# A change to a kernel

A Trainium2 kernel in Tile. Each change is traced through the code before it is run; then its result is given, and at the end why.

## The inputs

From the reference program:

~~~python
D_MODEL = 2048
BATCH = 1
SEQ = 512
DEPTH = 1
POOL_WINDOWS = (2, 4, 8, 16)
N_POOL_GROUPS = len(POOL_WINDOWS)
POOL_GROUP_WIDTH = D_MODEL // 8
POOL_WIDTH = N_POOL_GROUPS * POOL_GROUP_WIDTH
HEAD_DIM = 128
N_HEADS = D_MODEL // (2 * HEAD_DIM)
ATTN_WIDTH = N_HEADS * HEAD_DIM
Q_BLOCK = 128
N_BRANCHES = 2
BRANCH_WIDTH = POOL_WIDTH
IN_WIDTH = POOL_WIDTH + 3 * ATTN_WIDTH + N_HEADS
N_EXPERTS = 16
N_EXPERT_GROUPS = 4
EXPERTS_PER_GROUP = N_EXPERTS // N_EXPERT_GROUPS
TOP_K = 2
D_EXPERT = D_MODEL // 2
DISPATCH_BLOCK = 128
N_MOD = 6
EPS = 1e-6
kernel_name = "hybrid_pool_fox_grouped_moe_adaln"
_drawn_inputs = setup_inputs
def setup_inputs(seed: int = 0) -> dict:
    key = jax.random.key(seed)
    ks = jax.random.split(key, 20)
    nrm = jax.random.normal
    D = D_MODEL
    return {
        "x": nrm(ks[0], (BATCH, SEQ, D), jnp.float32),
        "c": nrm(ks[1], (BATCH, D), jnp.float32),
        "w_ada": nrm(ks[2], (DEPTH, D, N_MOD * D), jnp.float32) * (0.5 * D ** -0.5),
        "b_ada": 0.01 * nrm(ks[3], (DEPTH, N_MOD * D), jnp.float32),
        "norm_mix": 1.0 + 0.1 * nrm(ks[4], (DEPTH, D), jnp.float32),
        "norm_moe": 1.0 + 0.1 * nrm(ks[5], (DEPTH, D), jnp.float32),
        "w_in": nrm(ks[6], (DEPTH, D, IN_WIDTH), jnp.float32) * D ** -0.5,
        "b_forget": 3.0 + 0.5 * nrm(ks[7], (DEPTH, N_HEADS), jnp.float32),
        "w_pool": nrm(ks[8], (DEPTH, N_POOL_GROUPS, POOL_GROUP_WIDTH, POOL_GROUP_WIDTH), jnp.float32) * POOL_GROUP_WIDTH ** -0.5,
        "pool_scale": 1.0 + 0.1 * nrm(ks[9], (DEPTH, POOL_WIDTH), jnp.float32),
        "w_branch": nrm(ks[10], (DEPTH, N_BRANCHES, BRANCH_WIDTH, D), jnp.float32) * BRANCH_WIDTH ** -0.5,
        "w_gate": nrm(ks[11], (DEPTH, D, N_BRANCHES * D), jnp.float32) * D ** -0.5,
        "b_gate": 0.01 * nrm(ks[12], (DEPTH, N_BRANCHES * D), jnp.float32),
        "w_out": nrm(ks[13], (DEPTH, D, D), jnp.float32) * D ** -0.5,
        "w_router": nrm(ks[14], (D, N_EXPERTS), jnp.float32) * D ** -0.5,
        "b_router": 0.01 * nrm(ks[15], (N_EXPERTS,), jnp.float32),
        "w_exp_gate": nrm(ks[16], (DEPTH, N_EXPERTS, D, D_EXPERT), jnp.float32) * D ** -0.5,
        "w_exp_up": nrm(ks[17], (DEPTH, N_EXPERTS, D, D_EXPERT), jnp.float32) * D ** -0.5,
        "w_exp_down": nrm(ks[18], (DEPTH, N_EXPERTS, D_EXPERT, D), jnp.float32) * D_EXPERT ** -0.5,
        "norm_final": 1.0 + 0.1 * nrm(ks[19], (D,), jnp.float32),
    }
def setup_inputs(seed=0):
    import zlib
    import numpy as np
    out = dict(_drawn_inputs(seed))
    spreads = {}
    factors = {'b_ada': 2.71, 'b_gate': 46.703, 'pool_scale': 2.769}
    for name, (base, spread) in spreads.items():
        noise = np.random.default_rng([zlib.crc32(name.encode()), seed]).standard_normal(out[name].shape)
        drawn = base * np.exp(spread * noise) if base else spread * noise
        out[name] = __import__('jax').numpy.asarray(drawn.astype(out[name].dtype))
    for name, factor in factors.items():
        out[name] = (out[name] * factor).astype(out[name].dtype)
    return out
~~~

## The kernel

This version passes the check below. Parts that the changes do not touch are left out, as marked.

~~~python
import math
from contextlib import ExitStack
import concourse.bass as bass
import concourse.tile as tile
from concourse import mybir
from concourse._compat import with_exitstack
from concourse.masks import make_identity
F32 = mybir.dt.float32
F32R = mybir.dt.float32r
BF16 = mybir.dt.bfloat16
I32 = mybir.dt.int32
AF = mybir.ActivationFunctionType
ALU = mybir.AluOpType
AX = mybir.AxisListType
PSUM = bass.MemoryType.PSUM
P = 128
D = 2048
T = 512
NB = T // P
KD = D // P
H = 8
E = 16
FE = 1024
IN_W = 4104
MOD_W = 6 * D
EPS = 1e-6
BIG = 1e30
class Raw:
    def __init__(self, load, users):
# ... lines 30 to 36 stand in the diff
    waiting, late = [], []
    def products():
# ... lines 39 to 44 stand in the diff
        while nl < n:
            r = items[nl].raw
            if r is not None and r.tile is None:
                if held == bufs:
                    break
                r.tile = r.load()
                held += 1
            nl += 1
        if it.split:
            it.split()
        if it.raw is not None:
            it.raw.users -= 1
            held -= it.raw.users == 0
        if it.mm:
            waiting.append(it)
            if len(waiting) > split_ahead:
                products()
    while waiting:
        products()
    while late:
        late.pop(0)()
@with_exitstack
def trunk_kernel(ctx: ExitStack, tc: tile.TileContext, x, c, w_ada, b_ada, norm_mix, norm_moe, w_in,
                 b_forget, w_pool, pool_scale, w_branch, w_gate, b_gate, w_out, w_router, b_router,
                 w_exp_gate, w_exp_up, w_exp_down, norm_final, out, dbg=None):
    nc = tc.nc
    pe, act, dve, gp, sp = nc.tensor, nc.scalar, nc.vector, nc.gpsimd, nc.sync
    ctx.enter_context(tc.manual_schedule())
    x2d = x.rearrange("b t d -> (b t) d")
    out2d = out.rearrange("b t d -> (b t) d")
    wada = w_ada.rearrange("l k m -> (l k) m")
    win = w_in.rearrange("l k m -> (l k) m")
    wgate = w_gate.rearrange("l k m -> (l k) m")
    wout = w_out.rearrange("l k m -> (l k) m")
    zrows = tc.dram_tile([T, D], F32, name="zrows")
    acc = tc.dram_tile([T + P, D], F32, name="acc")
    modd = tc.dram_tile([2, KD, P], F32, name="modd")
    glob = ctx.enter_context(tc.tile_pool(name="glob", bufs=1, side="left"))
    ident = glob.tile([P, P], F32, name="ident")
    make_identity(nc, ident)
    ones = glob.tile([P, P], F32, name="ones")
    dve.memset(ones, 1.0)
    epst = glob.tile([P, 1], F32, name="epst")
    dve.memset(epst, EPS)
    vT = glob.tile([P, 88], F32, name="vT")
    bT = glob.tile([P, 96], F32, name="bT")
    modT = glob.tile([P, 96], F32, name="modT")
    cact = glob.tile([P, KD], F32, name="cact")
    aT = glob.tile([P, KD], F32, name="aT")
    aM = glob.tile([P, KD], F32, name="aM")
    rstd = glob.tile([P, NB], F32, name="rstd")
    ssq2 = glob.tile([P, NB * 8], F32, name="ssq2")
    wr = glob.tile([P, KD, E], F32, name="wr")
    act.dma_start(wr, w_router.rearrange("(k p) e -> p k e", p=P))
    cntw = glob.tile([P, 64], F32, name="cntw")
    gp.iota(cntw, pattern=[[0, 4], [1, 16]], base=1, channel_multiplier=0, allow_small_or_imprecise_dtypes=True)
    dve.reciprocal(cntw, cntw)
    for g in range(4):
        dve.tensor_scalar(cntw[:, g * 16:(g + 1) * 16], cntw[:, g * 16:(g + 1) * 16], float(2 << g), None,
                          op0=ALU.mult)
    brow = glob.tile([P, E], F32, name="brow")
    act.dma_start(brow, bass.AP(tensor=b_router.tensor, offset=b_router.offset, ap=[[0, P], [1, E]]))
    prio = glob.tile([P, E], F32, name="prio")
    gp.iota(prio, pattern=[[-1, E]], base=E, channel_multiplier=0, allow_small_or_imprecise_dtypes=True)
    tokid = glob.tile([P, NB], F32, name="tokid")
    gp.iota(tokid, pattern=[[P, NB]], base=0, channel_multiplier=1, allow_small_or_imprecise_dtypes=True)
    slot1 = glob.tile([P, P], F32, name="slot1")
    gp.iota(slot1, pattern=[[1, P]], base=1, channel_multiplier=0, allow_small_or_imprecise_dtypes=True)
    spare = glob.tile([P, 1], F32, name="spare")
    gp.iota(spare, pattern=[[0, 1]], base=T, channel_multiplier=1, allow_small_or_imprecise_dtypes=True)
    nspare = glob.tile([P, 1], F32, name="nspare")
    dve.tensor_scalar(nspare, spare, -1.0, None, op0=ALU.mult)
# ... lines 117 to 119 left out
    gp.memset(striu, 1.0)
    gp.affine_select(striu, striu, pattern=[[1, P]], compare_op=ALU.is_gt, fill=0.0, base=0, channel_multiplier=-1)
# ... lines 122 to 127 left out
    hpool = h_stack.enter_context(tc.tile_pool(name="hpool", bufs=1, side="left"))
    hh = hpool.tile([P, KD, T], F32R, name="hh")
    hl = hpool.tile([P, KD, T], F32R, name="hl")
    ring = {}
    def open_ring(name, raws, splits):
# ... lines 133 to 135 left out
        ring["pool"] = stack.enter_context(tc.tile_pool(name=name, bufs=1, side="left", reuse_waits="tile"))
# ... lines 137 to 139 left out
    psB = ps_stack.enter_context(tc.tile_pool(name="psB", bufs=1, space=PSUM))
    def pair(i):
        return psB.tile([P, 1024], F32, name=f"pp{i}", tag=f"pp{i}")
    def raw_tile():
        return ring["pool"].tile([P, 2048], F32, name="raw", tag="raw", bufs=ring["raws"])
    def split_tiles(raw, n):
# ... lines 146 to 148 left out
        dve.tensor_tensor(lo[:, :n], raw[:, :n], hi[:, :n].bitcast(F32), ALU.subtract)
# ... lines 150 to 155 left out
    apool = a_stack.enter_context(tc.tile_pool(name="apool", bufs=1, side="right"))
# ... lines 157 to 164 left out
    pv = pair(3)
# ... lines 166 to 171 left out
    xnT = apool.tile([P, KD, T], F32, name="xnT")
    sq = apool.tile([P, 1024], F32, name="sq")
    ssq = apool.tile([P, 2 * NB], F32, name="ssq")
    def newton_rstd(r, s, tmp):
        dve.tensor_scalar(s, s, 1.0 / D, EPS, op0=ALU.mult, op1=ALU.add)
# ... lines 177 to 180 left out
        dve.tensor_scalar(tmp, tmp, -0.5, 1.5, op0=ALU.mult, op1=ALU.add)
# ... lines 182 to 190 left out
    for b in range(NB):
        for hf in range(2):
            xh = xt[b][:, hf * 1024:(hf + 1) * 1024]
            dve.tensor_scalar(xh, xh, rstd[:, b:b + 1], None, op0=ALU.mult)
            pt = pair((2 * b + hf) % 3)
# ... lines 196 to 202 left out
    st = {}
    def ada_a_item(g, q):
# ... lines 205 to 212 left out
        raw = Raw(load, 1)
        def split():
# ... lines 215 to 218 left out
            for kk in range(4):
                k = 4 * q + kk
                s = cact[:, k:k + 1]
                if k >= KP:
                    adraw[k] = r[:, kk]
                    continue
                if k == 0 and g == 0:
                    dve.tensor_scalar(a, r[:, kk], s, None, op0=ALU.mult)
                elif k == 0:
                    act.activation(a, r[:, kk], AF.Copy, scale=s)
                else:
                    dve.scalar_tensor_tensor(a, r[:, kk], s, a, op0=ALU.mult, op1=ALU.add)
        return Item(raw, split, None)
    def ada_a_fin1(g):
        def split():
            if g == 0:
                st["accp"] = [pair(3)]
            misc = st["accp"][-1][:, 512:]
            a = adacc.pop(g)
            k0 = 2 * g
            for s in range(2):
                for kk in range(2):
                    i = 2 * s + kk
                    cols = slice(s * GW + kk * P, s * GW + (kk + 1) * P)
                    for k in range(KP, KD):
                        pe.matmul(misc[:, i:i + 1], lhsT=adraw[k][:, cols], rhs=cact[:, k:k + 1],
                                  start=k == KP, stop=False)
                    pe.matmul(misc[:, i:i + 1], lhsT=a[:, cols], rhs=ones[:, 0:1], start=False, stop=True)
# ... lines 247 to 249 left out
            dve.scalar_tensor_tensor(aT[:, k0:k0 + 2], scaleA[:, k0:k0 + 2], 1.0, nmixT[:, k0:k0 + 2],
                                     op0=ALU.add, op1=ALU.mult)
            for k in (k0, k0 + 1):
                h32[k] = apool.tile([P, T], F32, name="h32", tag="h32", bufs=2)
# ... lines 254 to 257 left out
        return Item(None, split, None)
    h32 = {}
    def ada_a_fin2(g):
        def split():
            for k in (2 * g, 2 * g + 1):
                dve.tensor_tensor(hl[:, k, :], h32.pop(k), hh[:, k, :].bitcast(F32), ALU.subtract)
        return Item(None, split, None)
    FIRST = [(0, 0), (1, 0), (0, 1), (1, 1), (0, 2), (1, 2), (0, 3)]
    def win_a_items(g):
# ... lines 267 to 273 left out
        raw = Raw(load, 2)
        def item(kk):
            k = 2 * g + kk
            cell = {}
            def split():
                cell["w"] = split_tiles(raw.tile[:, kk * 1024:(kk + 1) * 1024], 896)
            def mm():
                hi, lo = cell["w"]
                if k == 0:
                    st["accp"] = [pair(0), pair(1), pair(2)] + st["accp"]
                for i, (isk, h) in enumerate(FIRST):
                    o = st["accp"][i // 2][:, (i % 2) * 512:(i % 2) * 512 + 512]
                    w0 = isk * 512 + h * P
                    mm3(o, hi[:, w0:w0 + P], lo[:, w0:w0 + P], hh[:, k, :], hl[:, k, :], k == 0,
                        k == KD - 1)
            return [Item(raw, split), Item(None, mm)]
# ... lines 290 to 315 left out
    ampool = am_stack.enter_context(tc.tile_pool(name="ampool", bufs=1, side="right", reuse_waits="tile"))
    bh = ampool.tile([P, H, T], F32R, name="bh")
    bl = ampool.tile([P, H, T], F32R, name="bl")
    fpool = am_stack.enter_context(tc.tile_pool(name="fpool", bufs=1, side="right", reuse_waits="tile"))
    fa = fpool.tile([P, 8192], F32, name="fa")
    vt = fa[:, 0:4096].rearrange("p (b c) -> p b c", b=NB)
    prob = fa[:, 4096:5376]
    probT = fa[:, 5376:6656]
    lfa, lfb = fa[:, 6656:6688], fa[:, 6688:6720]
    bfrow = fa[:, 6720:6728]
    srow = fa[:, 6728:6744]
    triones = fa[:, 6784:7296]
    merged = fa.rearrange("p (n t) -> p n t", n=KD)
    UP = 16
    UW = T + UP
    fb = fpool.tile([P, 4 * 2 * UW], F32, name="fb")
    uall = fb.rearrange("p (g j t) -> p g j t", g=4, j=2)
    ft_stack = ctx.enter_context(ExitStack())
    ftpool = ft_stack.enter_context(tc.tile_pool(name="ftpool", bufs=1, side="left", reuse_waits="tile"))
    ft2 = ftpool.tile([40, T], F32R, name="ft2")
# ... lines 336 to 338 left out
    gp.memset(triones, 1.0)
    gp.affine_select(triones[:, 0:P], triones[:, 0:P], pattern=[[1, P]], compare_op=ALU.is_ge, fill=0.0,
                     base=0, channel_multiplier=-1)
    gp.memset(cmask, 0.0)
    gp.affine_select(cmask, cmask, pattern=[[-1, P]], compare_op=ALU.is_ge, fill=-BIG, base=0,
                     channel_multiplier=1)
    gp.memset(ft2.bitcast(F32), 0.0)
    gp.memset(nsel.bitcast(F32), 0.0)
    act.dma_start(bfrow, bass.AP(tensor=b_forget.tensor, offset=b_forget.offset, ap=[[0, P], [1, H]]))
    def mixer_consts():
        for p0 in (0, 32):
            act.activation(nsel[p0:p0 + H], ident[p0:p0 + H, p0:p0 + H, None].to_broadcast([H, H, P]),
                           AF.Copy, scale=-1.0)
        dve.tensor_copy(identb, ident)
    def qk_slot(h, isk):
        o = (2 * (h % 4) + isk) * T
        return fb[:, o:o + T]
    def put_qk(h, isk, ps):
        if isk:
            dve.tensor_copy(qk_slot(h, 1), ps)
        else:
            act.activation(qk_slot(h, 0), ps, AF.Copy, scale=1.0 / math.sqrt(P))
    rot = {"ids": [0, 1, 2, 3], "i": 0}
    def next_pair():
        i = rot["ids"][rot["i"] % len(rot["ids"])]
        rot["i"] += 1
        return pair(i)
    def pair_items(w, col0, mh, ml, post, nk=KD, take=None):
        items, cell = [], {}
        for q in range(nk // 8):
# ... lines 369 to 374 left out
            for hf in range(2):
                def split(raw=raw, hf=hf, q=q):
                    cell[q, hf] = split_tiles(raw.tile[:, hf * 1024:(hf + 1) * 1024], 1024)
                def mm(hf=hf, q=q):
# ... lines 379 to 382 left out
                    for j in range(2):
                        for kk in range(4):
                            k = q * 8 + hf * 4 + kk
                            ws = slice(kk * 256 + j * P, kk * 256 + (j + 1) * P)
                            mm3(ps[:, j * T:(j + 1) * T], hi[:, ws], lo[:, ws], mh[:, k, :], ml[:, k, :],
                                k == 0, k == nk - 1)
                items.append(Item(raw, split, mm))
        items[-1].after.append(lambda: post(cell["ps"]))
        return items
    def v_items():
        items = []
        for cg in range(3):
            cell = {}
            c0 = 3072 + 344 * cg
            for q in range(4):
# ... lines 398 to 403 left out
                for hf in range(2):
                    def split(raw=raw, hf=hf, q=q, cell=cell):
                        cell[q, hf] = split_tiles(raw.tile[:, hf * 688:(hf + 1) * 688], 688)
                    def mm(hf=hf, q=q, cell=cell, cg=cg):
# ... lines 408 to 410 left out
                        for b in range(NB):
                            o = cell["ps"][b // 2][:, (b % 2) * 512:(b % 2) * 512 + 344]
                            for kk in range(2):
                                k = q * 4 + hf * 2 + kk
                                ws = slice(kk * 344, (kk + 1) * 344)
                                sh, sl = hh[:, k, b * P:(b + 1) * P], hl[:, k, b * P:(b + 1) * P]
                                pe.matmul(o, lhsT=sh, rhs=hi[:, ws], start=k == 0, stop=False)
                                pe.matmul(o, lhsT=sh, rhs=lo[:, ws], start=False, stop=False)
                                pe.matmul(o, lhsT=sl, rhs=hi[:, ws], start=False, stop=k == KD - 1)
                    items.append(Item(raw, split, mm))
            def post(cell=cell, cg=cg):
                n = min(344, 1024 - 344 * cg)
                for b in range(NB):
                    o = cell["ps"][b // 2][:, (b % 2) * 512:(b % 2) * 512 + 344]
                    act.activation(vt[:, b, 344 * cg:344 * cg + n], o[:, :n], AF.Copy)
                    if cg == 2:
                        dve.tensor_add(lfa[:, b * H:(b + 1) * H], o[:, n:n + H], bfrow)
            items[-1].after.append(post)
        return items
    def forget():
        dve.tensor_scalar(lfb, lfa, -1.0, None, op0=ALU.mult)
        dve.tensor_tensor(lfb, lfa, lfb, ALU.min)
        act.activation(lfb, lfb, AF.Exp)
        act.activation(lfb, lfb, AF.Ln, bias=1.0)
        dve.scalar_tensor_tensor(lfb, lfa, 0.0, lfb, op0=ALU.min, op1=ALU.subtract)
    def forget_sum():
        ps = pair(3)
        f = ps[0:H, 512:1024]
        for b in range(NB):
            pe.matmul(f[:, b * P:], lhsT=lfb[:, b * H:(b + 1) * H], rhs=triones[:, 0:T - b * P],
                      start=b == 0, stop=b == NB - 1)
        act.activation(ft2[0:H, :], f, AF.Copy)
        dve.tensor_tensor(ft2[32:32 + H, :], f, ft2[0:H, :].bitcast(F32), ALU.subtract)
    POFF = [1152, 896, 512, 0]
    def att_scores(h):
        p2, p3 = pair(2), pair(3)
        at = [p2[:, 896:1024], p3[:, 0:256], p2[:, 512:896], p2[:, 0:512]]
        cell = att[h] = {"p2": p2, "p3": p3}
        q, k = qk_slot(h, 0), qk_slot(h, 1)
        for i in (3, 2, 1, 0):
            n = (i + 1) * P
            pe.matmul(at[i], lhsT=q[:, i * P:(i + 1) * P], rhs=k[:, 0:n], start=True, stop=False)
            pe.matmul(at[i], lhsT=nsel[:, h, :], rhs=ft2[:, 0:n], start=False, stop=False)
            pe.matmul(at[i][:, i * P:n], lhsT=identb, rhs=cmask, start=False, stop=True)
        for i in (3, 2, 1, 0):
            n = (i + 1) * P
            nm, sm = srow[:, i:i + 1], srow[:, 4 + i:5 + i]
            pr = prob[:, POFF[i]:POFF[i] + n]
            dve.tensor_reduce(nm, at[i], axis=AX.X, op=ALU.max, negate=True)
            act.activation(pr, at[i], AF.Exp, bias=nm, accum_out=sm)
        dve.reciprocal(srow[:, 8:12], srow[:, 4:8])
        for i in (3, 2, 1, 0):
            pr = prob[:, POFF[i]:POFF[i] + (i + 1) * P]
            dve.tensor_scalar(pr, pr, srow[:, 8 + i:9 + i], None, op0=ALU.mult)
    att = {}
    TOFF = [0, 512, 1024, 896]
    def att_turn(h):
        cell = att[h]
        for i in range(NB):
            for j in range(i + 1):
                o = TOFF[j] + (i - j) * P
                dst = cell["p2"][:, o:o + P] if o < 1024 else cell["p3"][:, o - 1024:o - 1024 + P]
                pe.transpose(dst, prob[:, POFF[i] + j * P:POFF[i] + (j + 1) * P], ident)
        act.activation(probT[:, 0:1024], cell["p2"], AF.Copy)
        dve.tensor_copy(probT[:, 1024:1280], cell["p3"][:, 0:256])
    def att_values(h):
        o = att.pop(h)["p3"][:, 512:1024]
        for j in range(NB):
            pe.matmul(o[:, j * P:], lhsT=vt[:, j, h * P:(h + 1) * P],
# ... lines 480 to 489 stand in the diff
        out_, cell = [], {}
        def load():
            r = raw_tile()
            sp.dma_start(r.rearrange("p (k c) -> p k c", c=P),
                         win[:, 2048 + 384:2048 + 512].rearrange("(k p) c -> p k c", p=P))
            return r
        raw = Raw(load, 2)
        for hf in range(2):
            def split(hf=hf):
                cell[hf] = split_tiles(raw.tile[:, hf * 1024:(hf + 1) * 1024], 1024)
            def mm(hf=hf):
                if hf == 0:
                    cell["ps"] = next_pair()
                hi, lo = cell[hf]
                for kk in range(8):
                    k = hf * 8 + kk
                    ws = slice(kk * P, (kk + 1) * P)
                    mm3(cell["ps"][:, 0:T], hi[:, ws], lo[:, ws], hh[:, k, :], hl[:, k, :], k == 0, k == KD - 1)
            out_.append(Item(raw, split, mm))
        out_[-1].after.append(lambda: put_qk(3, 1, cell["ps"][:, 0:T]))
        return out_
    def put_two(h, isk):
        def post(ps):
            for j in range(2):
                put_qk(h + j, isk, ps[:, j * T:(j + 1) * T])
        return post
    def put_u(g):
        def post(ps):
            dve.memset(uall[:, g, :, 0:UP], 0.0)
            act.activation(uall[:, g, :, UP:], ps.rearrange("p (j t) -> p j t", j=2), AF.Copy)
        return post
    main = k3_items()
    for h in (4, 6):
        for isk in range(2):
            main += pair_items(win, 1024 + 1024 * isk + h * P, hh, hl, put_two(h, isk))
    for g in range(4):
        main += pair_items(win, 256 * g, hh, hl, put_u(g))
    main[0].after.append(forget_sum)
    for h in range(H):
        main[4 * h + 1].after.insert(0, lambda h=h: att_scores(h))
        main[4 * h + 3].after.append(lambda h=h: att_turn(h))
        main[4 * h + 4].after.append(lambda h=h: att_values(h))
# ... lines 532 to 549 stand in the diff
            sp.dma_start(r.rearrange("p (q c) -> p q c", c=256),
                         w_pool.rearrange("l g (k p) c -> p (l g k) c", p=P))
            return r
# ... lines 553 to 565 stand in the diff
            return Item(raw, split)
        return [item(g) for g in range(4)]
    g_stack = ctx.enter_context(ExitStack())
    gp_ = {}
    def open_g():
        ft_stack.close()
        gp_["pool"] = g_stack.enter_context(tc.tile_pool(name="gpool", bufs=1, side="left", reuse_waits="tile"))
    def ada_b_items(vi, hf):
        cell, out_ = {}, []
        c0 = vi * D + hf * 1024
        for q in range(8):
            def load(q=q):
                r = raw_tile()
                sp.dma_start(r.rearrange("p (k c) -> p k c", k=2),
                             wada[q * 256:(q + 1) * 256, c0:c0 + 1024].rearrange("(k p) c -> p k c", p=P))
                return r
            raw = Raw(load, 1)
            def split(q=q, raw=raw):
                if q == 0:
                    cell["a"] = gp_["pool"].tile([P, 1024], F32, name="acc", tag="acc", bufs=2)
                for kk in range(2):
                    k = 2 * q + kk
                    r, s = raw.tile[:, kk * 1024:(kk + 1) * 1024], cact[:, k:k + 1]
                    if k == 0:
                        dve.tensor_scalar(cell["a"], r, s, None, op0=ALU.mult)
                    else:
                        dve.scalar_tensor_tensor(cell["a"], r, s, cell["a"], op0=ALU.mult, op1=ALU.add)
            out_.append(Item(raw, split))
        def fin1():
            cell["ps"] = ps = pair(3)
            for i in range(8):
                pe.matmul(ps[:, i:i + 1], lhsT=cell["a"][:, i * P:(i + 1) * P], rhs=ones[:, 0:1], start=True,
                          stop=True)
        def fin2():
            m = slice(vi * 16 + hf * 8, vi * 16 + hf * 8 + 8)
            dve.tensor_add(modT[:, m], cell["ps"][:, 0:8], bT[:, m])
            if vi == 4 and hf == 1:
                dve.scalar_tensor_tensor(aM, scaleM, 1.0, nmoeT, op0=ALU.add, op1=ALU.mult)
        return out_ + [Item(None, fin1), None, Item(None, fin2)]
    def mod_rows():
        ps = pair(3)
        rows = glob.tile([KD, 2, P], F32, name="modrows")
        pe.transpose(ps[0:KD, 0:P], shiftM, ident)
        pe.transpose(ps[0:KD, P:2 * P], gateM, ident)
        dve.tensor_copy(rows.rearrange("k s p -> k (s p)"), ps[0:KD, 0:2 * P])
        sp.dma_start(modd.rearrange("s k p -> k s p"), rows)
    def branch_items(br, p):
        cell = {}
        def gate_post(ps):
            cell["g"] = g = gp_["pool"].tile([P, 2 * T], F32, name="gS", tag="gS", bufs=2)
            for j in range(2):
                n = br * KD + 2 * p + j
                act.activation(g[:, j * T:(j + 1) * T], ps[:, j * T:(j + 1) * T], AF.Sigmoid,
                               bias=bgateT[:, n:n + 1])
        def y_post(ps):
            m, g = fa[:, p * 2 * T:(p + 1) * 2 * T], cell["g"]
            if br == 1:
                dve.tensor_mul(m, ps, g)
            else:
                dve.tensor_mul(g, ps, g)
                dve.tensor_add(m, m, g)
        return (pair_items(wgate, br * D + p * 256, hh, hl, gate_post),
                pair_items(w_branch[0, br], p * 256, bh, bl, y_post, nk=8))
    def split_merged(n):
        act.activation(hh[:, n, :], merged[:, n, :], AF.Copy)
        dve.tensor_tensor(hl[:, n, :], merged[:, n, :], hh[:, n, :].bitcast(F32), ALU.subtract)
    gates = []
# ... lines 633 to 647 stand in the diff
        for hf in range(2):
            side += ada_b_items(vi, hf)
    side.append(Item(None, mod_rows))
    main[33].after += [open_g, lambda: rot.update(ids=[0, 1], i=0)]
    items += main
    ns = 0
    for i, it in enumerate(gates):
        items.append(it)
        while ns < len(side) and ns < i * len(side) / (len(gates) - 8):
            if side[ns] is not None:
                items.append(side[ns])
            ns += 1
    c_stack = ctx.enter_context(ExitStack())
    b3_stack = ctx.enter_context(ExitStack())
    b3, c_ = {}, {}
    lg_pair = {}
    def open_b3():
        am_stack.close()
        g_stack.close()
        b3["pool"] = b3_stack.enter_context(tc.tile_pool(name="b3pool", bufs=1, side="left", reuse_waits="tile"))
        rot.update(ids=[0, 1], i=0)
        lg_pair["t"] = pair(3)
        c_["pool"] = c_stack.enter_context(tc.tile_pool(name="cpool", bufs=1, side="right", reuse_waits="tile"))
        c_["sh"] = c_["pool"].tile([P, D], F32, name="shrow")
        c_["gm"] = c_["pool"].tile([P, D], F32, name="gmrow")
# ... lines 673 to 688 stand in the diff
        cell = {}
        def x_load():
            cell["xr"] = xr = b3_tile("xr")
            sp.dma_start(xr.rearrange("p (b c) -> p b c", b=NB),
                         x2d[:, p * 256:(p + 1) * 256].rearrange("(b p) c -> p b c", p=P))
        def x_turn():
            ps, xr = pair(2), cell["xr"]
            for j in range(2):
                for b in range(NB):
                    pe.transpose(ps[:, j * T + b * P:j * T + (b + 1) * P],
                                 xr[:, b * 256 + j * P:b * 256 + (j + 1) * P], ident)
            cell["xT"] = xT = b3_tile("xT")
            act.activation(xT, ps, AF.Copy)
        def post(ps):
            cell["x2"], cell["z"] = x2, z = b3_tile("x2"), b3_tile("z")
            for j in range(2):
                n, js = 2 * p + j, slice(j * T, (j + 1) * T)
                dve.scalar_tensor_tensor(x2[:, js], ps[:, js], gateA[:, n:n + 1], cell["xT"][:, js],
                                         op0=ALU.mult, op1=ALU.add)
                act.activation(z[:, js], x2[:, js], AF.Copy, scale=aM[:, n:n + 1])
        def turn(src, ps):
            for b in range(NB):
                for j in range(2):
                    pe.transpose(ps[:, b * 256 + j * P:b * 256 + (j + 1) * P],
                                 src[:, j * T + b * P:j * T + (b + 1) * P], ident)
        def logits():
            lg = lg_pair["t"][:, 512:512 + NB * E]
            for j in range(2):
                k = 2 * p + j
                for b in range(NB):
                    pe.matmul(lg[:, b * E:(b + 1) * E], lhsT=cell["z"][:, j * T + b * P:j * T + (b + 1) * P],
                              rhs=wr[:, k, :], start=k == 0 and b == 0, stop=k == KD - 1,
                              skip_group_check=True)
        def z_turn():
            ps = pair(2)
            turn(cell["z"], ps)
            zt = b3_tile("tok")
            act.activation(zt, ps, AF.Copy)
            sp.dma_start(zrows[:, p * 256:(p + 1) * 256].rearrange("(b p) c -> p b c", p=P),
                         zt.rearrange("p (b c) -> p b c", b=NB))
        def x_out():
            ps = pair(2)
            turn(cell["x2"], ps)
            xt2 = b3_tile("tok")
            dve.tensor_copy(xt2, ps)
            for b in range(NB):
                act.activation(b3_tile("junk", 256), xt2[:, b * 256:(b + 1) * 256], AF.Square,
                               accum_out=ssq2[:, b * 8 + p:b * 8 + p + 1])
            sp.dma_start(acc[0:T, p * 256:(p + 1) * 256].rearrange("(b p) c -> p b c", p=P),
                         xt2.rearrange("p (b c) -> p b c", b=NB))
        it = pair_items(wout, p * 256, hh, hl, post)
        it[2].after.append(x_turn)
        return it, x_load, logits, z_turn, x_out
    outs = [out_items(p) for p in range(8)]
    b3_items = []
    for p in range(8):
        it = outs[p][0]
        if p == 0:
            gates[-1].after += [open_b3, outs[0][1]]
        else:
            it[0].after += [outs[p - 1][2], outs[p - 1][3]]
            it[1].after.append(outs[p - 1][4])
# ... lines 751 to 756 stand in the diff
    wd3 = w_exp_down.rearrange("l e f d -> (l e) f d")
    def craw_tile():
        return c_["pool"].tile([P, 2048], F32, name="craw", tag="craw", bufs=NCR)
    def csplit(raw):
        hi = c_["left"].tile([P, 2048], F32R, name="chi", tag="chi", bufs=LSC + 1)
        lo = c_["left"].tile([P, 2048], F32R, name="clo", tag="clo", bufs=LSC + 1)
        act.activation(hi, raw, AF.Copy)
        dve.tensor_tensor(lo, raw, hi.bitcast(F32), ALU.subtract)
        return hi, lo
    xs, gs, sets = {}, {}, {}
    def cset(e):
        return psC["pool"].tile([P, 2048], F32, name=f"set{e % 2}", tag=f"set{e % 2}")
    def rows3(ps, sh, sl, hi, lo, first, last):
        for n in range(4):
            pe.matmul(ps[:, n * 512:(n + 1) * 512], lhsT=sh, rhs=hi[:, n * 512:(n + 1) * 512], start=first,
                      stop=False)
        for n in range(4):
            pe.matmul(ps[:, n * 512:(n + 1) * 512], lhsT=sh, rhs=lo[:, n * 512:(n + 1) * 512], start=False,
                      stop=False)
        for n in range(4):
            pe.matmul(ps[:, n * 512:(n + 1) * 512], lhsT=sl, rhs=hi[:, n * 512:(n + 1) * 512], start=False,
                      stop=last)
    def gu_item(e, k):
        cell = {}
        def load():
            r = craw_tile()
            sp.dma_start(r[:, 0:FE], wg3[e, k * P:(k + 1) * P, :])
            sp.dma_start(r[:, FE:], wu3[e, k * P:(k + 1) * P, :])
            return r
        raw = Raw(load, 1)
        def split():
            cell["w"] = csplit(raw.tile)
        def mm():
            if k == 0:
                sets[e] = cset(e)
            xh, xl = xs[e]
            rows3(sets[e], xh[:, k, :], xl[:, k, :], *cell.pop("w"), k == 0, k == KD - 1)
        return Item(raw, split, mm)
    def d_item(e, k):
        cell = {}
        def load():
            r = craw_tile()
            sp.dma_start(r, wd3[e, k * P:(k + 1) * P, :])
            return r
        raw = Raw(load, 1)
        def split():
            cell["w"] = csplit(raw.tile)
        def mm():
            if k == 0:
                sets[e] = cset(e)
            gh, gl = gs[e]
            rows3(sets[e], gh[:, k, :], gl[:, k, :], *cell.pop("w"), k == 0, k == 7)
        return Item(raw, split, mm)
    def c_tile(name, shape, dt=F32, bufs=1):
        return c_["left"].tile(shape, dt, name=name, tag=name, bufs=bufs)
    def gather(e):
        g = xs[e] = c_tile("G", [P, D])
        if e < 1:
            gp.memset(g, 0.0)
        gp.indirect_dma_start(out=g, out_offset=None, in_=zrows[:],
                              in_offset=bass.IndirectOffsetOnAxis(ap=r_["dest"][:, e:e + 1], axis=0),
                              bounds_check=T - 1, oob_is_err=False)
    def prep_rows(e):
        hr = c_tile("hrow", [P, D])
        dve.scalar_tensor_tensor(hr, xs[e], r_["rs"][:, e:e + 1], c_["sh"], op0=ALU.mult, op1=ALU.add)
        xs[e] = hr
    def prep_turn(e):
        ps, hr = cset(e), xs[e]
        for k in range(KD):
            pe.transpose(ps[:, k * P:(k + 1) * P], hr[:, k * P:(k + 1) * P], ident)
        xh = c_tile("xh", [P, KD, P], F32R, 2)
        xl = c_tile("xl", [P, KD, P], F32R, 2)
        xs[e] = (xh, xl)
        fh, fl = xh.rearrange("p k s -> p (k s)"), xl.rearrange("p k s -> p (k s)")
        for q in range(4):
            qs = slice(q * 512, (q + 1) * 512)
            act.activation(fh[:, qs], ps[:, qs], AF.Copy)
            dve.tensor_tensor(fl[:, qs], ps[:, qs], fh[:, qs].bitcast(F32), ALU.subtract)
# ... lines 835 to 841 left out
    def glu_turn(e):
        ps, g = cset(e), gs[e]
# ... lines 844 to 848 left out
        for q in range(2):
            qs = slice(q * 512, (q + 1) * 512)
            act.activation(fh[:, qs], ps[:, qs], AF.Copy)
            dve.tensor_tensor(fl[:, qs], ps[:, qs], fh[:, qs].bitcast(F32), ALU.subtract)
    def put_out(e):
        y = c_tile("y", [P, D])
        dve.scalar_tensor_tensor(y, sets[e], r_["w"][:, e:e + 1], c_["gm"], op0=ALU.mult, op1=ALU.mult)
        gp.indirect_dma_start(out=acc[:], out_offset=bass.IndirectOffsetOnAxis(ap=r_["dest"][:, e:e + 1], axis=0),
                              in_=y, in_offset=None, compute_op=ALU.add)
    r_, psC = {}, {}
    gu = {e: [gu_item(e, k) for k in range(KD)] for e in range(E)}
    dn = {e: [d_item(e, k) for k in range(8)] for e in range(E)}
    c_items = gu[0][:]
    for e in range(E):
        nxt = gu.get(e + 1, [])
        c_items += nxt[:LEAD] + dn[e] + nxt[LEAD:]
        gu[e][15].after.append(lambda e=e: glu(e))
        (nxt[LEAD - 2] if nxt else gu[e][15]).after.append(lambda e=e: glu_turn(e))
        dn[e][7].after.append(lambda e=e: put_out(e))
        if e + 1 < E:
            gu[e][LEAD].after.append(lambda e=e: gather(e + 1))
            gu[e][7].after.append(lambda e=e: prep_rows(e + 1))
            gu[e][9].after.append(lambda e=e: prep_turn(e + 1))
    def prefetch(it):
        it.raw.tile = it.raw.load()
    for i in range(NCR):
        b3_items[3 + 4 * i].after.append(lambda i=i: prefetch(c_items[i]))
    items += b3_items
    run_items(items, RB, LSB)
# ... lines 878 to 885 left out
    kept = ctx.enter_context(tc.tile_pool(name="kept", bufs=1, side="left", reuse_waits="tile"))
    cl_stack = ctx.enter_context(ExitStack())
    c_["left"] = cl_stack.enter_context(tc.tile_pool(name="cleft", bufs=1, side="left", reuse_waits="tile"))
    rt_stack = ctx.enter_context(ExitStack())
    rt = rt_stack.enter_context(tc.tile_pool(name="rt", bufs=1, side="left", reuse_waits="tile"))
# ... lines 891 to 895 left out
    def over(t, n):
        return t[:, :, None].to_broadcast([P, t.shape[1], n])
# ... lines 898 to 901 left out
    for b in range(NB):
        bs = slice(b * E, (b + 1) * E)
        dve.scalar_tensor_tensor(lg[:, bs], lg_pair["t"][:, 512 + b * E:512 + (b + 1) * E], rs2[:, b:b + 1], cst,
                                 op0=ALU.mult, op1=ALU.add)
    m4 = rtile("m4", NB)
    dve.tensor_reduce(m4, b_e(lg), axis=AX.X, op=ALU.max)
    dve.tensor_tensor(b_e(lg), b_e(lg), over(m4, E), ALU.subtract)
# ... lines 909 to 912 left out
    dve.tensor_tensor(b_e(pr), b_e(pr), over(t4, E), ALU.mult)
    sel = rtile("sel")
    dve.tensor_tensor(b_e(sel), b_e(pr), brow[:, None, :].to_broadcast([P, NB, E]), ALU.add)
    hi2, lo2 = rtile("hi2", 32), rtile("lo2", 32)
    sv = sel.rearrange("p (g e) -> p g e", e=4)
    hv, lv = hi2.rearrange("p (g e) -> p g e", e=2), lo2.rearrange("p (g e) -> p g e", e=2)
    dve.tensor_tensor(hv, sv[:, :, 0:2], sv[:, :, 2:4], ALU.max)
    dve.tensor_tensor(lv, sv[:, :, 0:2], sv[:, :, 2:4], ALU.min)
    g1, g2 = rtile("g1", 16), rtile("g2", 16)
    dve.tensor_tensor(g2, hv[:, :, 0], hv[:, :, 1], ALU.min)
    dve.tensor_tensor(g1, lv[:, :, 0], lv[:, :, 1], ALU.max)
# ... lines 924 to 926 left out
    def first_best(out_, val, n, prio):
# ... lines 928 to 930 left out
        dve.tensor_tensor(o3, o3, prio[:, None, 0:n].to_broadcast([P, NB, n]), ALU.mult)
# ... lines 932 to 934 left out
    dve.tensor_scalar(g2, g2, -1.0, BIG, op0=ALU.add, op1=ALU.mult)
# ... lines 936 to 938 left out
    dve.scalar_tensor_tensor(sel, o1, -2.0 * BIG, sel, op0=ALU.mult, op1=ALU.add)
# ... lines 940 to 948 left out
    dve.tensor_tensor(vv[:, :, :, 3], b_e(pr), over(t4, E), ALU.mult)
# ... lines 950 to 952 left out
    pp = pair(0)
# ... lines 954 to 958 left out
    dve.scalar_tensor_tensor(posm, pp[:, 0:NBE], 1.0, o1, op0=ALU.add, op1=ALU.mult)
# ... lines 960 to 964 left out
    def tables(e0, n):
        ps = pair(1)
# ... lines 967 to 973 left out
        dve.scalar_tensor_tensor(desf[:, es], tab[:, es, 1], nspare, tab[:, es, 0], op0=ALU.mult, op1=ALU.add)
# ... lines 975 to 983 left out
    dve.tensor_copy(mb3.rearrange("p (b j e) -> p b j e", b=NB, j=3)[:, :, :, 0:E],
                    b_e(mb)[:, :, None, :].to_broadcast([P, NB, 3, E]))
    eid, thr = rtile("eid", P), rtile("thr", P)
    gp.iota(eid, pattern=[[0, P]], base=0, channel_multiplier=1, allow_small_or_imprecise_dtypes=True)
# ... lines 988 to 992 left out
    po = pair(2)
# ... lines 994 to 1000 left out
    dve.scalar_tensor_tensor(place[0:NR], po[0:NR, 512:513], 1.0, full[0:NR], op0=ALU.add, op1=ALU.mult)
    dve.tensor_scalar(oh8[0:NR], slot1[0:NR, 0:8], place[0:NR], None, op0=ALU.is_equal)
    pl = pair(0)
    pe.matmul(pl[:, 0:8], lhsT=eid[0:NR], rhs=oh8[0:NR], start=True, stop=True)
    pe.matmul(pl[:, 8:16], lhsT=thr[0:NR], rhs=oh8[0:NR], start=True, stop=True)
    pe.matmul(pl[:, 16:17], lhsT=ones[0:NR], rhs=full[0:NR], start=True, stop=True)
# ... lines 1007 to 1019 left out
    ov_pool = ov_stack.enter_context(tc.tile_pool(name="ov", bufs=1, side="left", reuse_waits="tile"))
    n_more = nc.values_load(morei[0:1, 16:17], min_val=0, max_val=7)
    with tc.For_i(0, n_more, 1) as i:
# ... lines 1023 to 1028 left out
        dve.tensor_scalar(place4, place4, first, None, op0=ALU.subtract)
        ps = cset(0)
# ... lines 1031 to 1036 left out
        dve.scalar_tensor_tensor(df, tb[:, 1:2], nspare, tb[:, 0:1], op0=ALU.mult, op1=ALU.add)
# ... lines 1038 to 1040 left out
        gp.memset(row, 0.0)
        gp.indirect_dma_start(out=row, out_offset=None, in_=zrows[:], in_offset=idx, bounds_check=T - 1,
                              oob_is_err=False)
        dve.scalar_tensor_tensor(row, row, tb[:, 2:3], c_["sh"], op0=ALU.mult, op1=ALU.add)
        def parts(src, n):
            hi, lo = ov_tile(f"hi{n}", [P, n], F32R), ov_tile(f"lo{n}", [P, n], F32R)
            act.activation(hi, src, AF.Copy)
            dve.tensor_tensor(lo, src, hi.bitcast(F32), ALU.subtract)
            return hi, lo
        def turned(src, n):
            ps = cset(1)
            for k in range(n // P):
                pe.transpose(ps[:, k * P:(k + 1) * P], src[:, k * P:(k + 1) * P], ident)
# ... lines 1054 to 1056 left out
        def weights(srcs):
            raw = ov_tile("raw", [P, 2048])
# ... lines 1059 to 1062 left out
            dve.tensor_tensor(lo, raw, hi.bitcast(F32), ALU.subtract)
            return hi, lo
        xh, xl = parts(turned(row, D), D)
        ps = cset(0)
        for k in range(KD):
            ks = slice(k * P, (k + 1) * P)
            rows3(ps, xh[:, ks], xl[:, ks], *weights([(0, wg3[bass.ds(e, 1), ks, :]), (FE, wu3[bass.ds(e, 1), ks, :])]),
                  k == 0, k == KD - 1)
# ... lines 1071 to 1074 left out
        ps = cset(0)
# ... lines 1076 to 1078 left out
        dve.scalar_tensor_tensor(row, ps, tb[:, 3:4], c_["gm"], op0=ALU.mult, op1=ALU.mult)
        gp.indirect_dma_start(out=acc[:], out_offset=idx, in_=row, in_offset=None, compute_op=ALU.add)
    ov_stack.close()
    c_stack.close()
    fin = ctx.enter_context(tc.tile_pool(name="fin", bufs=1, side="left", reuse_waits="tile"))
    nf = fin.tile([P, D], F32, name="nf")
    sp.dma_start(nf, bass.AP(tensor=norm_final.tensor, offset=norm_final.offset, ap=[[0, P], [1, D]]))
    for b in range(NB):
        t = fin.tile([P, D], F32, name="t", tag="t", bufs=NB)
        sp.dma_start(t, acc[b * P:(b + 1) * P, :])
# ... lines 1089 to 1092 left out
        dve.scalar_tensor_tensor(t, t, r1, nf, op0=ALU.mult, op1=ALU.mult)
# ... lines 1094 to 1097 left out
_OUTS = [((1, T, D), "float32")]
def kernel(**inputs):
# ... lines 1100 to 1104 left out
    for name in _INS:
        a = _np.ascontiguousarray(inputs[name])
        arrays[f"in_{name}_dram"] = a
        args.append(nc.dram_tensor(f"in_{name}_dram", a.shape, mybir.dt.from_np(a.dtype),
                                   kind="ExternalInput").ap())
    for i, (shape, dtype) in enumerate(_OUTS):
        dt = mybir.dt.from_np(_np.dtype(dtype))
        args.append(nc.dram_tensor(f"out_{i}_dram", shape, dt, kind="ExternalOutput").ap())
# ... lines 1113 to 1116 left out
~~~

## The check

Each version is built for the chip and then run in the instruction-level simulator with its race detector on. The run must end, and the outputs must be finite and agree with the reference within bounds. A version can fail by a data race, a semaphore race, a deadlock, NaN or inf, wrong values, a read of memory that it has not written, or a refusal by the build. The simulator fills memory that was never written with NaN and refuses most reads of bytes that still belong to an earlier tile. Tile gives a tile its slot at its first write; tiles of one tag take their slots in the order in which the code first writes them, while other ready work may be reordered; a deadlock over slots is found when the kernel is built.

## Change 1, to the kernel above

~~~diff
--- before.py
+++ after.py
@@ -30,7 +30,7 @@
         self.load, self.users, self.tile = load, users, None
 class Item:
     def __init__(self, raw=None, split=None, mm=None):
-        self.raw, self.split, self.mm, self.after = raw, split, mm, []
+        self.raw, self.split, self.mm, self.before, self.after = raw, split, mm, [], []
 def run_items(items, bufs, split_ahead, held=0):
     n = len(items)
     nl = 0
@@ -39,6 +39,8 @@
         while late:
             late.pop(0)()
         it = waiting.pop(0)
+        for f in it.before:
+            f()
         it.mm()
         late.extend(it.after)
     for it in items:
@@ -480,10 +482,14 @@
                       rhs=probT[:, TOFF[j]:TOFF[j] + T - j * P], start=j == 0, stop=j == NB - 1)
         act.activation(bh[:, h, :], o, AF.Copy)
         dve.tensor_tensor(bl[:, h, :], o, bh[:, h, :].bitcast(F32), ALU.subtract)
-    for i, (isk, h) in enumerate(FIRST):
-        put_qk(h, isk, st["accp"][i // 2][:, (i % 2) * 512:(i % 2) * 512 + 512])
-    mixer_consts()
+    def put_first(pairs):
+        for i, (isk, h) in enumerate(FIRST):
+            if i // 2 in pairs:
+                put_qk(h, isk, st["accp"][i // 2][:, (i % 2) * 512:(i % 2) * 512 + 512])
     items = v_items()
+    items[0].before.append(lambda: put_first((0, 1)))
+    items[1].before.append(lambda: put_first((2, 3)))
+    items[3].after.append(mixer_consts)
     items[-1].after.append(forget)
     items[-1].after.append(lambda: rot.update(ids=[0, 1], i=0))
     def k3_items():
@@ -532,18 +538,21 @@
     def pool_windows(g):
         w = 2 << g
         u = uall[:, g]
-        src = u
-        for lv in range(g + 1):
+        def scratch(lv):
+            o = 6080 + (lv % 2) * 2 * UW
+            return fa[:, o:o + 2 * UW].rearrange("p (j t) -> p j t", j=2)
+        def double(lv):
             sh = 1 << lv
-            o = 6080 + (lv % 2) * 2 * UW
-            dst = fa[:, o:o + 2 * UW].rearrange("p (j t) -> p j t", j=2)
             lo = 2 * sh - 1
+            src, dst = scratch(lv - 1) if lv else u, scratch(lv)
             dve.tensor_add(dst[:, :, lo:], src[:, :, lo:], src[:, :, lo - sh:UW - sh])
-            src = dst
-        dve.tensor_mul(src[:, :, UP:UP + w], src[:, :, UP:UP + w],
-                       cntw[:, None, g * 16:g * 16 + w].to_broadcast([P, 2, w]))
-        dve.scalar_tensor_tensor(u[:, :, UP:], src[:, :, UP:], 1.0 / w, u[:, :, UP:], op0=ALU.mult,
-                                 op1=ALU.subtract)
+        def mean():
+            src = scratch(g)
+            dve.tensor_mul(src[:, :, UP:UP + w], src[:, :, UP:UP + w],
+                           cntw[:, None, g * 16:g * 16 + w].to_broadcast([P, 2, w]))
+            dve.scalar_tensor_tensor(u[:, :, UP:], src[:, :, UP:], 1.0 / w, u[:, :, UP:], op0=ALU.mult,
+                                     op1=ALU.subtract)
+        return [lambda lv=lv: double(lv) for lv in range(g + 1)] + [mean]
     def pool_items():
         def load():
             r = raw_tile()
@@ -553,13 +562,14 @@
         raw = Raw(load, 4)
         def item(g):
             def split():
-                ps = pair(2)
+                ps = pair(2 + g % 2)
                 wp = raw.tile.rearrange("p (g k c) -> p g k c", g=4, k=2)
                 for j in range(2):
+                    for k in range(2):
+                        pe.matmul(ps[:, j * T:(j + 1) * T], lhsT=wp[:, g, k, j * P:(j + 1) * P],
+                                  rhs=uall[:, g, k, UP:], start=k == 0, stop=k == 1)
+                for j in range(2):
                     o, n = ps[:, j * T:(j + 1) * T], 2 * g + j
-                    for k in range(2):
-                        pe.matmul(o, lhsT=wp[:, g, k, j * P:(j + 1) * P], rhs=uall[:, g, k, UP:],
-                                  start=k == 0, stop=k == 1)
                     act.activation(bh[:, n, :], o, AF.Copy, scale=pscT[:, n:n + 1])
                     dve.scalar_tensor_tensor(bl[:, n, :], o, pscT[:, n:n + 1], bh[:, n, :].bitcast(F32),
                                              op0=ALU.mult, op1=ALU.subtract)
@@ -633,15 +643,15 @@
     for br in (1, 0):
         for p in range(8):
             gi, yi = branch_items(br, p)
-            if br == 1 and p == 0:
-                for g in range(4):
-                    gi[g].after.append(lambda g=g: pool_windows(g))
+            if br == 1 and p < 4:
+                for it, f in zip(gi + yi, pool_windows(p)):
+                    it.after.append(f)
             if br == 0 and p == 0:
                 gi = [i for two in zip(gi, pool_items()) for i in two]
             if br == 0 and p == 7:
-                for n in range(14):
-                    gi[-1].after.append(lambda n=n: split_merged(n))
-                yi[-1].after += [lambda: split_merged(14), lambda: split_merged(15)]
+                for n in range(KD):
+                    it = gi[-1] if n < 5 else yi[0] if n < 10 else yi[1]
+                    it.after.append(lambda n=n: split_merged(n))
             gates += gi + yi
     side = []
     for vi in (2, 4, 3, 5):
@@ -673,16 +683,19 @@
         for i, n in enumerate(("sh", "gm")):
             m = modd[i:i + 1].rearrange("s k p -> s (k p)")
             sp.dma_start(c_[n], m.to_broadcast([P, D]))
+        z = b3["pool"].tile([P, 256], F32, name="zero")
+        gp.memset(z, 0.0)
+        act.dma_start(acc[T:T + P, :].rearrange("p (r c) -> p r c", c=256),
+                      z[:, None, :].to_broadcast([P, 8, 256]))
+    def shift_logits():
         w3 = b3["pool"].tile([P, KD, E], F32, name="wshift")
         dve.tensor_tensor(w3, wr, shiftM[:, :, None].to_broadcast([P, KD, E]), ALU.mult)
         wsum = b3["pool"].tile([P, E], F32, name="wsum")
         dve.tensor_reduce(wsum, w3.rearrange("p k e -> p e k"), axis=AX.X, op=ALU.add)
-        pe.matmul(lg_pair["t"][:, 0:E], lhsT=ones, rhs=wsum, start=True, stop=True)
+        b3["wsum"] = wsum
+    def shift_sum():
+        pe.matmul(lg_pair["t"][:, 0:E], lhsT=ones, rhs=b3["wsum"], start=True, stop=True)
         dve.tensor_copy(cst, lg_pair["t"][:, 0:E])
-        z = b3["pool"].tile([P, 256], F32, name="zero")
-        gp.memset(z, 0.0)
-        act.dma_start(acc[T:T + P, :].rearrange("p (r c) -> p r c", c=256),
-                      z[:, None, :].to_broadcast([P, 8, 256]))
     def b3_tile(name, n=1024):
         return b3["pool"].tile([P, n], F32, name=name, tag=name, bufs=1)
     def out_items(p):
@@ -751,6 +764,8 @@
         if p < 7:
             it[3].after.insert(0, outs[p + 1][1])
         b3_items += it
+    b3_items[0].after.append(shift_logits)
+    b3_items[2].after.append(shift_sum)
     NCR, LSC, LEAD = 7, 2, 3
     wg3 = w_exp_gate.rearrange("l e k f -> (l e) k f")
     wu3 = w_exp_up.rearrange("l e k f -> (l e) k f")
~~~

### Trace

1. Hunks in order.
 - `Item` gains `before`, and `products()` runs `it.before` ahead of `it.mm()`.
 - The seven first evacuations (pairs 0 to 3 into `fb`) move into the v phase, on items 0 and 1. `mixer_consts` moves to `items[3].after`.
 - `pool_windows(g)` returns g+2 closures over scratch `fa[6080:8192]` and `uall[:, g]`.
 - The pool item uses `pair(2 + g % 2)` instead of `pair(2)`, so tag `pp3` gains users. Its four matmuls come first, then the evacuations.
 - The window closures spread over gate groups p = 0..3 of `br == 1`. `split_merged` spreads over `gi[-1]`, `yi[0]` and `yi[1]` of the last group.
 - The `zero` tile and its DMA stay in `open_b3`. `shift_logits` and `shift_sum` become hooks on `b3_items[0]` and `b3_items[2]`.

2. `before` hooks: can item 0's matmuls overwrite pairs 0 and 1 before they are evacuated? `rot` is `ids=[0,1,2,3], i=0`, and `next_pair()` is called within the v phase. The lines that take `cell["ps"]` are left out, but the two-tile indexing `cell["ps"][b // 2]` implies two pairs per column group: 0,1 for cg 0, then 2,3, then 0,1. `put_first((0, 1))` covers i = 0..3 and is issued ahead of item 0's mm. `put_first((2, 3))` covers i = 4..6, i.e. `accp[2]` both halves and `accp[3][:, 0:512]`, and is issued ahead of item 1's mm. Pair 2 is retaken at item 8. All seven q/k slots get written, and `k3_items` supplies the eighth. The reads of the old tiles come earlier in the code than the new tiles' first writes.

3. `mixer_consts` writes `nsel` and `identb`. Their first reader is `att_scores(0)` on `main[1].after`, 24 v items later. The zeroing `gp.memset(nsel...)` stands before all items. Writer precedes reader.

4. Window closures by hand. For g = 0 they are double(0) and mean. `double(0)`: sh 1, lo 1, `src = u`, `dst = fa[6080:7136]`; mean reads `scratch(0)`. For g = 3: lo = 1, 3, 7, 15, alternating 6080 and 7136; lv 3 lands at 7136 and mean reads `scratch(3)`, also 7136. Each level reads from `lo - sh` = 0, 1, 3, 7, which is where the level below begins to be valid. `lv=lv` binds per closure, and `w` and `u` belong to each call.

5. Does anything land in the scratch between two closures? `y_post` of group p writes `fa[p*1024:(p+1)*1024]`; groups 0..3 end at 4096. Group 5 (5120..6144) is the first to touch 6080, and the last closure sits on `yi[0]` of p = 3. `probT` (5376..6656) is last read by `att_values(7)` on `main[32]`, before `gates[0].after`. `put_u(3)` is on `main[33].after`, also earlier. The zip has 6 items for at most 5 closures, so none is dropped.

6. `pair(2 + g % 2)`: is `pp3` idle while pool items 1 and 3 run? Other users near those items are `fin1` (`cell["ps"] = ps = pair(3)`, written by PE) and `fin2`, which reads it with `dve.tensor_add(modT[:, m], cell["ps"][:, 0:8], ...)`. These are separate items, with a `None` between them. Both are `Item(None, f)`, so `f` is the split and runs as soon as the item is reached. `Item(raw, split)` for the pool likewise runs at once. Item order therefore decides code order.

7. Counting. `pair_items` gives 4 items at nk 16 and 2 at nk 8, which agrees with `main` having 2 + 16 + 16 = 34 entries and `main[33]` as its last. `gates` = 16 * 6 + 4 = 100, so the divisor is 92. `br == 1` takes indices 0..47. Then gi0 = 48, pool0 = 49, gi1 = 50, pool1 = 51, gi2 = 52, pool2 = 53, gi3 = 54, pool3 = 55. `side` has 8 groups of 11 (8 loads, fin1, None, fin2) plus `mod_rows` = 89.

8. side[k] is placed after the first i with k < i * 89 / 92.
 - k = 41 (group 3 fin1): i > 42.4, so 43. k = 43 (fin2): i > 44.4, so 45. Pool1 at 51 is clear of that pair.
 - Group 4 is k = 44..54. k = 52 (fin1): i > 53.75, so after i = 54. k = 54 (fin2): i > 55.82, so after i = 56.
 - Pool3 is i = 55.
 The sequence is gi3, fin1, pool3, gi of the next slot, fin2. Pool3 has g = 3, so it asks for `pair(3)` between fin1's write and fin2's read.

9. What happens to the slot? Tag `pp3` in `psB` has one slot. Fin1's tile is released only after its accessors, including fin2's `tensor_add`. Pool3's first matmul is the new tile's first write, so on PE it waits for fin2 on DVE. Fin2 stands in DVE's program after pool3's `dve.scalar_tensor_tensor(bl[:, n, :], o, ...)`, which reads that matmul's result. `tc.manual_schedule()` is entered, and the VectorE queue is strict FIFO (the Trainium skill, PSUM page), so fin2 cannot overtake. PE waits for DVE and DVE waits for PE: a closed cycle. The former `pair(2)` kept all four pool items off this tag.

10. Could pending products place fin2 earlier? Products pop only items with `mm`; fin2 has none, and pool3 is reached first whatever `LSB` is. The cycle stands.

11. `split_merged`: n < 5 runs after the last gate's matmuls have read `hh`, and the remaining `yi` items read only `bh`/`bl`. n = 10..15 follow `y_post`, already first in `yi[1].after`. Merged rows 0..9 were complete at p = 4.

12. `shift_logits` makes `wsum` on `b3_items[0]`; `shift_sum` reads it on `b3_items[2]` and writes bank `[:, 0:E]` of the pair, whereas logits use the bank at 512 and start on `b3_items[4]`. `cst` is read only after the run.

13. Weighing: the hooks, the windows, the merged split and the shift pieces hold. Pool item 3 on `pair(3)` between fin1 and fin2 of side group 4 is certain on every schedule, since it follows from item order. The expected first failure is a slot deadlock found at build. A read of a replaced tile would be the alternative only if the slot were handed over early, which release after all accessors rules out.

Verdict before the run: it deadlocks (chance of passing: 4 in 100).

### Result

The version deadlocked.

~~~text
DeadlockException: Deadlock detected!
Tile pp3_5007 (needed by I-5008, InstMatmult from kernel.py::569) is waiting for a slot of tag 'pp3' (without tag= or offset=, a tile's tag is its name) of pool 'psB' (bufs=1); all of that tag's slots are held by pp3_4998.
Tile raw_5016 (needed by I-5017, InstDMACopy from kernel.py::373) is waiting for a slot of tag 'raw' (without tag= or offset=, a tile's tag is its name) of pool 'ringB' (bufs=3); all of that tag's slots are held by raw_4827, raw_4966, raw_4996.
If the tiles on a line above must be live at the same time, raise bufs= for their tag or give some of them another tag.
  line 1128, in kernel: with tile.TileContext(nc) as tc:
~~~

## Trying a fix

Steps 8 and 9 found it: pp3_5007, wanted by matmul I-5008, is pool item 3's tile, and pp3_4998 is group 4's from `fin1`. The wait of raw_5016 likely follows. Swapping the parity keeps two pairs while item 3 leaves `pp3`.

~~~diff
--- before.py
+++ after.py
@@ -563,5 +563,5 @@
         def item(g):
             def split():
-                ps = pair(2 + g % 2)
+                ps = pair(3 - g % 2)
                 wp = raw.tile.rearrange("p (g k c) -> p g k c", g=4, k=2)
                 for j in range(2):
~~~

Pool items 0 and 2 take `pair(3)` at gate indices 49 and 53, between group 3's `fin2` after 45 and group 4's `fin1` after 54. Items 1 and 3 take `pair(2)`, which nothing else uses there. No tile size or count changes. The remaining risk is a fault behind the deadlock, in the moved evacuations, window closures or shift hooks; their order holds on the printed lines, so a pass is likely. Chance of passing: 88 in 100.

The patched version passed the check.

The run confirms that swapping the parity ends the cycle, and that no second fault shows in the simulator; the patched version was not run on a chip, and the hunks it keeps were not tested singly. The patch cures the fault and keeps the alternation of the pool items. With it, `fin1` of group 4 waits for pool item 2's evacuations. The patch rests on the item counts: it holds because no span from a `fin1` to its `fin2` covers gate index 49 or 53. The try's "their order holds on the printed lines" says too much: the lines that take the pairs of the v phase are left out, so the order of the moved evacuations rests partly on an inference.

## Why change 1 failed

A tag with one slot passes to a new tile only after the last use of the old one. When the code puts that use, on its own engine, behind an instruction that needs the new tile, and the engines keep the written order, neither can proceed. The message shows which tile holds the slot; the order comes from the item list. Before the change, `pair(2)` kept the pool items apart from the tile that `fin1` and `fin2` share.

On a chip. The build stops while the instructions are being ordered, so no program exists and nothing reaches a chip.

The trace in hindsight. Steps 8 and 9 decided it, and the run of change 1 bears them out.

Step 3 is false in "24 v items later": `mixer_consts` hangs on item 3 and `att_scores(0)` on `main[1]`, which is item 25, so the second hook sits 22 items after the first.

Step 8 is false in "gi of the next slot": the item at 56 is the first `yi` item of p = 0, since the zipped list ends at 55.

Step 2 inferred the pair order of the v phase from left-out lines. The patched version leaves that order, the new hooks and the window closures as they were and passes, so the simulator found no fault in them; the pass does not show the pair order itself.

To carry over. When a step in an interleaved item list moves to another tag, compute its position among the items that first write and last use that tag's tiles. Where the new tile finds every slot of the tag held, check that at least one of the last uses that would free a slot does not itself have to wait for an instruction that needs the new tile.
